# A change to a kernel

A Trainium2 kernel in raw Bass. Each change is traced through the code before it is run; then its result is given, and at the end why.

## The inputs

From the reference program:

~~~python
D_MODEL = 1024
BATCH = 1
SEQ = 512
DEPTH = 2
DEC_BATCH = 8
DEC_SEQ = 1
PAST_LEN = 2048
PAGE_SIZE = 128
N_A = DEPTH // 2
N_B = DEPTH - N_A
PLE_DIM = 256
EPS = 1e-6
GLA_HEADS = 4
GLA_DK = D_MODEL // 2
GLA_DV = D_MODEL
GLA_HK = GLA_DK // GLA_HEADS
GLA_HV = GLA_DV // GLA_HEADS
GATE_RANK = 16
GATE_NORM = 16.0
CHUNK = 64
GLA_IN = 2 * GLA_DK + 2 * GLA_DV + GATE_RANK
SB_HEADS = 16
SB_HD = D_MODEL // SB_HEADS
SB_WIDTH = SB_HEADS * SB_HD
Q_BLOCK = 128
SB_BIAS_INIT = -8.0
kernel_name = 'yoco_gla_stickbreaking_step'
_drawn_inputs = setup_inputs
def setup_inputs(seed: int = 0) -> dict:
    key = jax.random.key(seed)
    ks = jax.random.split(key, 24)
    n_pages = PAST_LEN // PAGE_SIZE
    n_pool = (DEC_BATCH * n_pages * 5) // 4
    def nrm(k, shape, scale=1.0):
        return jax.random.normal(k, shape, jnp.float32) * scale
    perm = jax.random.permutation(ks[5], n_pool)[:DEC_BATCH * n_pages]
    page_table = perm.reshape(DEC_BATCH, n_pages).astype(jnp.int32)
    return {
        'x_prompt': nrm(ks[0], (BATCH, SEQ, D_MODEL)),
        'x_sample': nrm(ks[1], (DEC_BATCH, DEC_SEQ, D_MODEL)),
        'state_gla': nrm(ks[2], (N_A, DEC_BATCH, GLA_HEADS, GLA_HK, GLA_HV), 0.3),
        'cache_k': nrm(ks[3], (n_pool, PAGE_SIZE, SB_HEADS, SB_HD)),
        'cache_v': nrm(ks[4], (n_pool, PAGE_SIZE, SB_HEADS, SB_HD)),
        'page_table': page_table,
        'p_prompt': nrm(ks[6], (DEPTH, BATCH, SEQ, PLE_DIM)),
        'p_sample': nrm(ks[7], (DEPTH, DEC_BATCH, DEC_SEQ, PLE_DIM)),
        'g_pre': 1.0 + nrm(ks[8], (DEPTH, D_MODEL), 0.05),
        'w_ple_gate': nrm(ks[9], (DEPTH, D_MODEL, D_MODEL), D_MODEL ** -0.5),
        'w_ple_up': nrm(ks[10], (DEPTH, PLE_DIM, D_MODEL), 0.5 * PLE_DIM ** -0.5),
        'g_ple': 1.0 + nrm(ks[11], (DEPTH, D_MODEL), 0.05),
        'gla_w_in': nrm(ks[12], (N_A, D_MODEL, GLA_IN), D_MODEL ** -0.5),
        'gla_w_gk2': nrm(ks[13], (N_A, GATE_RANK, GLA_DK), GATE_RANK ** -0.5),
        'gla_b_gk': nrm(ks[14], (N_A, GLA_DK), 0.1),
        'gla_g_out': 1.0 + nrm(ks[15], (N_A, GLA_HV), 0.05),
        'gla_w_out': nrm(ks[16], (N_A, GLA_DV, D_MODEL), 0.5 * GLA_DV ** -0.5),
        'g_kv': 1.0 + nrm(ks[17], (D_MODEL,), 0.05),
        'w_kv': nrm(ks[18], (D_MODEL, 2 * SB_WIDTH), D_MODEL ** -0.5),
        'sb_w_in': nrm(ks[19], (N_B, D_MODEL, 2 * SB_WIDTH), D_MODEL ** -0.5),
        'sb_bias': SB_BIAS_INIT + nrm(ks[22], (N_B, SB_HEADS), 0.3),
        'sb_w_out': nrm(ks[20], (N_B, SB_WIDTH, D_MODEL), 0.5 * SB_WIDTH ** -0.5),
        'g_final': 1.0 + nrm(ks[21], (D_MODEL,), 0.05),
    }
def setup_inputs(seed=0):
    import zlib
    import numpy as np
    out = dict(_drawn_inputs(seed))
    spreads = {}
    factors = {'cache_k': 8.0,
     'cache_v': 7.744,
     'g_ple': 8.0,
     'gla_g_out': 4.168,
     'sb_w_in': 8.0,
     'sb_bias': 8.0,
     'sb_w_out': 7.562}
    for name, (base, spread) in spreads.items():
        noise = np.random.default_rng([zlib.crc32(name.encode()), seed]).standard_normal(out[name].shape)
        drawn = base * np.exp(spread * noise) if base else spread * noise
        out[name] = __import__('jax').numpy.asarray(drawn.astype(out[name].dtype))
    for name, factor in factors.items():
        out[name] = (out[name] * factor).astype(out[name].dtype)
    return out
~~~

## The kernel

This version passes the check below. Parts that the changes do not touch are left out, as marked.

~~~python
import concourse.bass as bass
from concourse import mybir
from contextlib import ExitStack
F32 = mybir.dt.float32
F32R = mybir.dt.float32r
BF16 = mybir.dt.bfloat16
I32 = mybir.dt.int32
ALU = mybir.AluOpType
ACT = mybir.ActivationFunctionType
AX = mybir.AxisListType
P = 128
D = 1024
KT = D // P
NP_TOK = 512
NS = 8
T = NP_TOK + NS
H2 = T // 2
TB = NP_TOK // P
# ... lines 19 to 25 left out
SH, HD = 16, 64
NPG = 16
PAST = P * NPG
NPAGES = NS * NPG
# ... lines 30 to 39 left out
    _m += 1 if _name == "gk" else _n * _per
NJOBS = _j
WITH_SAMPLES = ("g1", "K", "V", "wo1", "ple1")
UNSPLIT = ("wo0", "ple0", "q1", "g1")
GFINAL, GOUT, BGK, NVEC = 40, 48, 50, 54
X_SETS = ("A", "B", "A", "B", "B", "B", "A")
X_GAIN = (0, GOUT, 16, 8, 32, None, 24)
X_SPLIT = (0, 4, 5, 6)
S_STAGES = (("qk", 8), ("v", 8), ("g", 8), ("wo", 8), ("up", 2), ("ple", 8), ("q1", 8))
S_BLOCKS = [(name, k) for name, n in S_STAGES for k in range(n)]
S_FIRST = {name: sum(n for _, n in S_STAGES[:i]) for i, (name, _) in enumerate(S_STAGES)}
S_DONE = {name: S_FIRST[name] + n for name, n in S_STAGES}
S_BANK = {"qk": 2, "v": 6, "g": 2, "wo": 5, "up": 6, "ple": 7, "q1": 5}
S_WIDE = S_FIRST["q1"]
NSB = len(S_BLOCKS)
PAGES_AT = {}
for _name, _c in (("v", (0, 0, 0, 2, 2, 2, 2, 2)), ("g", (2,) * 8), ("wo0", (5,) * 6 + (4,) * 2), ("ple0", (4,) * 8),
                  ("q1", (4,) * 8)):
    for _u in range(PHASES[_name][1]):
        PAGES_AT[PHASES[_name][0] + _u] = _c[_u]
PAGES_THROUGH = {}
_n = 0
for _j in range(PHASES["g1"][0]):
    _n = min(NPAGES, _n + PAGES_AT.get(_j, 0))
    PAGES_THROUGH[_j] = _n
# ... lines 65 to 71 stand in the diff
    SLOT_TURN.append(len(_before) + 1)
    SLOT_LAST.append(_before[-1] if _before else None)
QUAD = 4
PAIR_BUF, PAIR_TURN = {}, {}
for _p in range(1, NJOBS // 2):
    _first = PHASES[UNSPLIT[0]][0] // 2
    _native = _first <= _p < PHASES["K"][0] // 2
    PAIR_BUF[_p] = (1, 0, 2, 3)[(_p - _first) % 4] if _native else _p % 2
    PAIR_TURN[_p] = sum(b == PAIR_BUF[_p] for b in PAIR_BUF.values())
assert PHASES[UNSPLIT[0]][0] // 2 % 2 == 1
ZW = NPG * P + SH
ZBANKS = ((1, 256, (1,)), (0, 512, (0, 2)), (2, 512, (3,)))
ZB = {0: (0, 0), 2: (0, P), 1: (1, 0), 3: (2, 0)}
PSEG = {0: 0, 2: 128, 1: 512, 3: 768}
SEG = {0: 0, 2: 129, 1: 514, 3: 771}
NZ = P * (1 + 2 + 3 + 4)
AB = {0: (3, 0), 1: (4, 0), 3: (4, 384), 2: (1, 256)}
AO = {0: 0, 1: 512, 3: 896, 2: 1024}
def phase_of(job):
    for name, (j0, n, m0) in PHASES.items():
        if j0 <= job < j0 + n:
            return name
    raise ValueError(job)
def tiles_through(job):
    if job < PHASES["q"][0]:
# ... lines 97 to 105 left out
def pages_at(job):
    return range(PAGES_THROUGH.get(job - 1, 0), PAGES_THROUGH.get(job, NPAGES))
# ... lines 108 to 119 left out
QUADS = NPAGES // QUAD
PER_SAMPLE = NPG // QUAD
# ... lines 122 to 132 left out
def build(nc, x_prompt, x_sample, state_gla, cache_k, cache_v, page_table, p_prompt, p_sample,
# ... lines 134 to 136 left out
    with ExitStack() as ctx:
        top = [(nc.sbuf_base + 63) // 64 * 64]
        def at(name, shape, dt, offset):
            return nc.alloc_sbuf_tensor_at(name, shape, dt, offset=offset)
        def size(shape, dt=F32):
            n = 2 if dt == BF16 else 4
            for s in shape[1:]:
                n *= s
            return (n + 63) // 64 * 64
        def new(name, shape, dt=F32):
            t = at(name, shape, dt, top[0])
            top[0] += size(shape, dt)
            assert top[0] <= nc.sbuf_usable_end, (name, top[0] - nc.sbuf_usable_end)
            return t
        hT = new("hT", [P, KT, T])
# ... lines 152 to 157 left out
        work = new("work", [P, 4, T])
        sqacc = new("sqacc", [P, T])
        rstd = new("rstd", [P, T])
# ... lines 161 to 167 left out
        biasbc = new("biasbc", [P, SH])
        nbiasbc = new("nbiasbc", [P, SH])
        biascol = new("biascol", [P, 1])
        nbiascol = new("nbiascol", [P, 1])
        ptab = new("ptab", [1, NPAGES], I32)
# ... lines 173 to 177 left out
        slot = [new(f"slot{i}", [P, D]) for i in range(4)]
        off_zq = top[0]
        zs = new("zs", [P, ZW])
        zall = at("zall", [P, NPG, P], F32, off_zq)
        qb = new("qb", [P, 2, D])
        offA = top[0]
        xa_hi, xa_lo = new("xa_hi", [P, KT, T], F32R), new("xa_lo", [P, KT, T], F32R)
# ... lines 185 to 199 left out
        assert top[0] <= offA, top[0] - offA
        kmask = work[:, 2:4, :].rearrange("p a b -> p (a b)")[:, 0:NS * P].rearrange("p (b n) -> p b n", b=NS)
        top[0] = off_phase
        offB = off_phase
# ... lines 204 to 207 left out
        vtok = new("vtok", [P, TB, D])
        dec = new("dec", [P, GH, NCH])
        top[0] = off_s0 + size([P, TB, D]) + size([P, P])
# ... lines 211 to 216 left out
        kdtok = new("kdtok", [P, 2, TB, P])
        attT = new("attT", [P, 2, NP_TOK])
        off_states = top[0]
        states = new("states", [P, NCH, HV])
        gE, gD = ([at(f"{n}{i}", [P, NP_TOK], F32, off_states + (2 * i + e) * size([P, NP_TOK])) for i in range(2)]
                  for e, n in enumerate(("gE", "gD")))
        end_gla = top[0]
        xin = at("xin", [P, TB, D], F32, off_phase)
        vrows = at("vrows", [NVEC, P], F32, off_s0)
        s0 = at("s0", [P, NS * GH, HV], F32, off_s0)
        assert off_s0 + size([P, NS * GH, HV]) <= off_small
        w_up0 = at("w_up0", [P, 2, D], F32, off_phase + 2 * size([P, KT, T]))
        pT0 = at("pT0", [P, 2, NP_TOK], F32, off_small)
        oP = offA + size([P, KT, T])
        pin0 = at("pin0", [P, TB, PLE], F32, oP)
        xn = {1: at("xn1", [P, KT, T], F32, offA), 2: at("xn2", [P, KT, T], F32, offB), 3: at("xn3", [P, KT, T], F32, oP)}
        xb_hi, xb_lo = (at(n, [P, KT, T], F32R, offB + i * size([P, KT, T])) for i, n in enumerate(("xb_hi", "xb_lo")))
        top[0] = offA
        q1T = new("q1T", [P, KT, NP_TOK])
        K1T = new("K1T", [P, KT, T])
        assert top[0] <= off_phase
        top[0] = offB + 2 * size([P, KT, T])
        g1T = new("g1T", [P, KT, T])
        off_V1 = top[0]
        V1 = new("V1", [P, TB, D])
        assert end_gla <= nc.sbuf_usable_end
# ... lines 243 to 248 stand in the diff
        ps1 = at("ps1", [NS, PLE], F32, offA + size([P, TB, PLE]))
        ystage = at("ystage", [P, TB, D], F32, offB)
        ysrow = at("ysrow", [NS, D], F32, offB + size([P, TB, D]))
        bmask, ob = qb[:, 0, :], qb[:, 1, :]
        ssig = at("ssig", [P, PAST], F32, off_zq + size([P, ZW]))
        scum = at("scum", [P, PAST + 1], F32, off_V1)
# ... lines 255 to 261 stand in the diff
        sA = {name: bank[b][:, 0:HV] for name, b in S_BANK.items()}
        sB, sC = bank[3], bank[2]
        def chunk_bank(c):
            return bank[6 + c % 2][:, (c // 2 % 2) * HV:(c // 2 % 2 + 1) * HV]
        sems = {}
        def S(name):
            if name not in sems:
                sems[name] = ctx.enter_context(nc.semaphore(name))
            return sems[name]
        block = ctx.enter_context(nc.Block())
        def weight_pair_source(p):
            name = phase_of(2 * p)
            o = (2 * p - PHASES[name][0]) * P
            w, c0 = {"q": (gla_w_in[0], 0), "k": (gla_w_in[0], 512), "v": (gla_w_in[0], 1024),
                     "g": (gla_w_in[0], 2048), "wo0": (gla_w_out[0], 0), "ple0": (w_ple_gate[0], 0),
                     "q1": (sb_w_in[0], 0), "g1": (sb_w_in[0], D), "K": (w_kv, 0), "V": (w_kv, D),
                     "wo1": (sb_w_out[0], 0), "ple1": (w_ple_gate[1], 0)}[name]
            return w.rearrange("(k p) n -> p k n", p=P)[:, :, c0 + o:c0 + o + 2 * P]
        def raw_pair(p):
            return w_raw[:, p % 2, :].rearrange("p (k n) -> p k n", k=KT)
        def whole_view(j):
            return w_unsplit[PAIR_BUF[j // 2]].rearrange("p (k n) -> p k n", k=KT)[:, :, P * (j % 2):P * (j % 2 + 1)]
        def pair_buffer(p):
            return w_unsplit[PAIR_BUF[p]].rearrange("p (k n) -> p k n", k=KT)
        def split_views(j):
# ... lines 287 to 289 left out
        def tokens_of(x_set):
            return T if x_set >= 3 else NP_TOK
# ... lines 292 to 312 left out
        assert max(map(query_job, range(NS))) < PHASES["g1"][0]
        @block.sync
        def _(sp):
            for r0, n, v in ((0, 16, g_pre), (16, 16, g_ple), (32, 8, g_kv), (GFINAL, 8, g_final),
                             (GOUT, 2, gla_g_out), (BGK, 4, gla_b_gk)):
                flat = v if len(v.shape) == 1 else v.rearrange("a b -> (a b)")
                sp.dma_start(vrows[r0:r0 + n, :], flat.rearrange("(r c) -> r c", c=P)).then_inc(S("vec_in"), 16)
            sp.dma_start(biasrow[0:1, 0:SH], sb_bias).then_inc(S("bias_in"), 16)
            sp.wait_ge(S("s_zero"), 2)
            for g in range(GH):
                sp.dma_start(xs[SW * g:SW * g + NS, :], x_sample[:, 0, g * HV:(g + 1) * HV]).then_inc(S("xs_in"), 16)
            sp.dma_start(psS[0:NS, :], p_sample[0, :, 0, :]).then_inc(S("xs_in"), 16)
            def slot_free(e):
# ... lines 326 to 328 left out
                if before < NSB:
                    sp.wait_ge(S("s_used"), before + 1)
                elif before < NSB + NPAGES:
                    n = before - NSB
                    if on_act(n):
                        sp.wait_ge(S("k_act"), summed_by_act(n + 1))
                    else:
                        sp.wait_ge(S("k_used"), n + 1 - summed_by_act(n + 1))
                else:
                    sp.wait_ge(S("v_used"), (before - NSB - NPAGES) // QUAD + 1)
            def load_block(i):
                name, k = S_BLOCKS[i]
                w, c0 = {"qk": (gla_w_in[0], 0), "v": (gla_w_in[0], 1024), "g": (gla_w_in[0], 2048), "wo": (gla_w_out[0], 0),
                         "up": (w_ple_up[0], 0), "ple": (w_ple_gate[0], 0), "q1": (sb_w_in[0], 0)}[name]
                slot_free(i)
                sp.dma_start(slot[SLOT_OF[i]][:], w[k * P:(k + 1) * P, c0:c0 + D]).then_inc(S(f"slot_in{SLOT_OF[i]}"), 16)
            for i in range(S_FIRST["g"]):
                load_block(i)
                if i == 1:
                    sp.dma_start(w2[:, :], gla_w_gk2[0]).then_inc(S("w2_in"), 16)
                    sp.dma_start(ptab[0:1, :], page_table.rearrange("b n -> (b n)").rearrange("(o n) -> o n", o=1)).then_inc(S("ptab_in"), 16)
            sp.wait_ge(S("gcol_t"), 1)
            sp.dma_start(s0[:, :, :], state_gla[0].rearrange("b h k v -> k (b h) v")).then_inc(S("s0_in"), 16)
            for i in range(S_FIRST["g"], NSB):
                load_block(i)
            def load_page(n):
# ... lines 355 to 360 stand in the diff
            for n in range(2 * NPAGES):
                if n == FEW:
                    sp.wait_ge(S("o_mm"), GH)
                    sp.wait_ge(S("st_out"), 16 * GH)
                    sp.dma_start(w_up0[:, :, :], w_ple_up[0].rearrange("(k p) n -> p k n", p=P)).then_inc(S("up_in"), 16)
                load_page(n)
            sp.wait_ge(S("z_p"), len(ZBANKS) * SH)
            sp.dma_start(pin1[:, :, :], p_prompt[1, 0].rearrange("(b p) d -> p b d", p=P)).then_inc(S("p1_in"), 16)
            sp.dma_start(ps1[:, :], p_sample[1, :, 0, :]).then_inc(S("p1_in"), 16)
            for k in range(KT):
                sp.wait_ge(S("y_out"), k + 1)
                sp.dma_start(y_prompt[0].rearrange("(b p) d -> p b d", p=P)[:, :, k * P:(k + 1) * P],
                             ystage[:, :, k * P:(k + 1) * P]).then_inc(S("results"), 16)
            sp.dma_start(y_sample[:, 0, :], ysrow[:, :]).then_inc(S("results"), 16)
            sp.wait_ge(S("results"), 16 * (KT + 1))
            sp.wait_ge(S("st_out"), 16 * GH)
            sp.wait_ge(S("ss_out"), 16)
            sp.wait_ge(S("kv_ss"), 16 * 4)
            for e in range(4):
                sp.wait_ge(S(f"k_st{e}"), 16 * KT // 4)
            sp.wait_ge(S("v_st"), 16)
        @block.gpsimd
        def _(pool):
            own = Steps(pool, S("pool_steps"))
# ... lines 385 to 415 left out
            def sum_squares(n):
                pool.wait_ge(S("sq"), n + 1)
                if n % KT == 0:
# ... lines 419 to 421 left out
                    nc.gpsimd.tensor_copy(sqacc[:], work[:, n % 2, :]).then_inc(S("sq_added"), 1)
                else:
                    pool.wait_ge(S("sq_added"), n - 3 * KT)
                    nc.gpsimd.tensor_tensor(sqacc[:], sqacc[:], work[:, n % 2, :], ALU.add).then_inc(S("sq_added"), 1)
            def multiply_pages(job):
                for n in pages_at(job):
                    if on_pool(n):
                        s = SLOT_OF[NSB + n]
                        pool.wait_ge(S("qb_in"), n // NPG + 1)
                        pool.wait_ge(S(f"slot_in{s}"), 16 * SLOT_TURN[NSB + n])
                        nc.gpsimd.tensor_tensor(slot[s][:], slot[s][:], qb[:, (n // NPG) % 2, :],
# ... lines 433 to 441 left out
            part = bmask.rearrange("p (h d) -> p h d", d=HD)
            own.then(nc.gpsimd.affine_select(out=part, in_=part, compare_op=ALU.not_equal, fill=1.0, base=0,
                                             pattern=[[1, SH], [0, HD]], channel_multiplier=-1))
            own.then(nc.gpsimd.affine_select(out=part, in_=part, compare_op=ALU.not_equal, fill=1.0, base=32,
                                             pattern=[[1, SH], [0, HD]], channel_multiplier=-1))
            own.then(nc.gpsimd.affine_select(out=part, in_=part, compare_op=ALU.not_equal, fill=1.0, base=64,
                                             pattern=[[1, SH], [0, HD]], channel_multiplier=-1))
            nc.gpsimd.affine_select(out=part, in_=part, compare_op=ALU.not_equal, fill=1.0, base=96,
                                    pattern=[[1, SH], [0, HD]], channel_multiplier=-1).then_inc(S("bmask"), 1)
# ... lines 451 to 453 left out
        def _(act):
# ... lines 455 to 490 left out
            def square(n, src):
                if n >= 3 * KT + 2:
                    act.wait_ge(S("sq_added"), n - 3 * KT - 1)
                elif n >= 2:
                    act.wait_ge(S("sq_summed"), n - 1)
                nc.scalar.activation(work[:, n % 2, 0:tokens_of((0, 2, 3, 5, 6)[n // KT])], src, ACT.Square).then_inc(S("sq"), 1)
            def rms(i):
                if i < 3:
                    act.wait_ge(S("sq_summed"), KT * (i + 1))
                else:
                    act.wait_ge(S("ss_mm"), i - 2)
                if i < 2:
                    nc.scalar.activation(rstd[:, 0:NP_TOK], bank[7], ACT.Sqrt, bias=epsc[:], scale=1.0 / D).then_inc(S("r_sqrt"), 1)
                else:
                    nc.scalar.activation(halves(rstd[:]), pp[3][:, :, 0:H2], ACT.Sqrt,
                                         bias=epsc[:], scale=1.0 / D).then_inc(S("r_sqrt"), 1)
# ... lines 507 to 521 left out
            s_root(0, sC[:, 320:321], D)
            nc.scalar.copy(biasbc[:], sC[:, 416:416 + SH])
            nc.scalar.activation(nbiasbc[:], sC[:, 416:416 + SH], ACT.Copy, scale=-1.0)
# ... lines 525 to 557 left out
            s_root(2, sC[:, 320:321], D)
# ... lines 559 to 568 left out
            s_root(3, sC[:, 320:321], D)
# ... lines 570 to 574 left out
            def sum_page(job):
                for n in filter(on_act, pages_at(job - 1)):
                    act.wait_ge(S("k_mul_pool"), pool_pages(n + 1))
                    b = n // NPG
                    for h in range(SH):
                        part = slot[SLOT_OF[NSB + n]][:, h * HD:(h + 1) * HD]
                        ins = nc.scalar.activation(part, part, ACT.Copy,
                                                   accum_out=zall[:, n % NPG, b * SH + h:b * SH + h + 1])
# ... lines 583 to 587 left out
            def v_rows(u):
# ... lines 589 to 591 left out
                nc.scalar.copy(vtok[:, :, u * P:(u + 1) * P], bank[4].rearrange("p (b n) -> p b n", b=TB)).then_inc(S("v_out"), 1)
# ... lines 593 to 619 left out
            def o_copies(h):
# ... lines 621 to 626 left out
                nc.scalar.activation(work[:, 0, 0:NP_TOK], bank[6], ACT.Square)
                nc.scalar.activation(work[:, 1, 0:NP_TOK], bank[7], ACT.Square).then_inc(S("o_out"), 1)
# ... lines 629 to 632 left out
            for u in range(8):
# ... lines 634 to 640 left out
                sigmoid_tile(u, gT[:, u, :], work[:, 2 + u % 2, 0:NP_TOK])
# ... lines 642 to 681 left out
            for u in range(8):
# ... lines 683 to 687 left out
                sigmoid_tile(8 + u, work[:, 2 + u % 2, 0:NP_TOK], work[:, 2 + u % 2, 0:NP_TOK])
# ... lines 689 to 700 left out
            def kv_tile(t):
                u = t % 8
                dst = V1[:, :, u * P:(u + 1) * P]
# ... lines 704 to 708 left out
                nc.scalar.copy(dst, bank[4].rearrange("p (b n) -> p b n", b=TB))
# ... lines 710 to 716 left out
                if t % 4 == 3:
                    out = (k_sample if t < 8 else v_sample)[:, 0].rearrange("b h d -> b (h d)")
                    c0 = (u - 3) * P
                    act.dma_start(out[:, c0:c0 + 512], sqacc[0:NS, 0:512]).then_inc(S("kv_ss"), 16)
                if t == 15:
                    act.dma_start(v_prompt[0].rearrange("(b p) h d -> p b (h d)", p=P), V1[:, :, :]).then_inc(S("v_st"), 16)
            def sample_sigmoids(g):
                act.wait_ge(S("z_t"), g + 1)
                c = slice(g * 512, (g + 1) * 512)
                nc.scalar.activation(scum[:, c], bank[6 + g % 2], ACT.Sigmoid, bias=nbiascol[:], scale=-HD ** -0.5)
                nc.scalar.activation(ssig[:, c], bank[6 + g % 2], ACT.Sigmoid, bias=biascol[:],
                                     scale=HD ** -0.5).then_inc(S("s1_sig"), 1)
# ... lines 729 to 731 left out
            def head_sigmoids(h):
                if h >= 2:
                    act.wait_ge(S("at_t"), h - 1)
                for e, (bk, cols, blocks) in enumerate(ZBANKS):
                    act.wait_ge(S("z_p"), h * len(ZBANKS) + e + 1)
                    for q in blocks:
                        c0, n = ZB[q][1], (q + 1) * P
                        nc.scalar.activation(pcum[h % 2][:, SEG[q]:SEG[q] + n], bank[bk][:, c0:c0 + n], ACT.Sigmoid,
                                             bias=nbiasbc[:, h:h + 1], scale=-HD ** -0.5)
                    p0 = PSEG[blocks[0]]
                    nc.scalar.activation(psig[h % 2][:, p0:p0 + cols], bank[bk][:, 0:cols], ACT.Sigmoid,
                                         bias=biasbc[:, h:h + 1], scale=HD ** -0.5).then_inc(S("sig_p"), 1)
            for i in range(24):
                j = PHASES["g1"][0] + i
                if i < 8:
                    loads_at(j)
                    if i == 0:
                        sum_page(j)
                    act.wait_ge(S("evac"), tiles_through(j))
                    if i >= 2:
                        act.wait_ge(S("silu"), 8 + i - 1)
                    sigmoid_tile(16 + i, g1T[:, i, :], work[:, 2 + i % 2, :])
                    if i in (1, 2):
                        sample_sigmoids(2 * i - 2)
                        sample_sigmoids(2 * i - 1)
                    if i >= 4:
                        x_hi(4 * KT + 2 * i - 8, hT[:, 2 * i - 8, :])
                        x_hi(4 * KT + 2 * i - 7, hT[:, 2 * i - 7, :])
                    if i in (5, 6):
                        sample_weights_out(2 * i - 10)
                        sample_weights_out(2 * i - 9)
                if i >= 7:
                    split_hi(j + 1)
                if i >= KV_LAG + 8:
                    kv_tile(i - KV_LAG - 8)
            for t in range(16 - KV_LAG, 16):
                kv_tile(t)
            head_sigmoids(0)
            for h in range(SH):
                if h + 1 < SH:
                    head_sigmoids(h + 1)
            act.wait_ge(S("o_p"), SH)
            act.wait_ge(S("v_st"), 16)
            act.dma_start(w_up1[:, :, :], w_ple_up[1].rearrange("(k p) n -> p k n", p=P)).then_inc(S("up_in"), 16)
            act.wait_ge(S("so1_used"), NS)
            for i in range(KT):
                x_hi(5 * KT + i, g1T[:, i, :])
            for u in range(8):
                j = PHASES["wo1"][0] + u
                split_hi(j + 1)
                act.wait_ge(S("evac"), tiles_through(j))
                if u == 0:
                    for c in range(2):
                        embedding(c, 3 + c, pT1, bank[4 + c])
                        nc.scalar.copy(pT1[:, c, NP_TOK:T], bank[6 + c][:, 0:NS]).then_inc(S("p_out"), 1)
                x_hi(6 * KT + u, hT[:, u, :])
                square(3 * KT + u, hT[:, u, :])
            for u in range(8):
                j = PHASES["ple1"][0] + u
                split_hi(j + 1)
                if u == 0:
                    rms(3)
                act.wait_ge(S("evac"), tiles_through(j))
                sigmoid_tile(24 + u, work[:, 2 + u % 2, :], work[:, 2 + u % 2, :])
                act.wait_ge(S("h_new"), 8 + u + 1)
                square(4 * KT + u, hT[:, u, :])
            rms(4)
            for k in range(KT):
                act.wait_ge(S("yt_t"), k + 1)
                nc.scalar.copy(ystage[:, :, k * P:(k + 1) * P], bank[4 + k % 2].rearrange("p (b n) -> p b n", b=TB))
                nc.scalar.copy(ysrow[:, k * P:(k + 1) * P], bank[6 + k % 2][0:NS, 0:P]).then_inc(S("y_out"), 1)
        @block.vector
        def _(dve):
# ... lines 805 to 829 left out
            def recip(i):
                dve.wait_ge(S("r_sqrt"), i + 1)
                t = NP_TOK if i < 2 else T
# ... lines 833 to 845 left out
            nc.vector.tensor_copy(biasrow[0:1, SH:P].rearrange("o (b h) -> o b h", h=SH),
                                  biasrow[0:1, 0:SH].unsqueeze(1).to_broadcast([1, NS - 1, SH])).then_inc(S("bias_row"), 1)
# ... lines 848 to 930 left out
            normed(PHASES["v"][0], work[:, 2, :])
            dve.wait_ge(S("s_t"), 5)
            s_stationary(hsB, 8)
            nc.vector.tensor_copy(hT[:, :, NP_TOK:T].rearrange("p (g v) t -> p v g t", v=SV),
                                  by_feature(sB[:, 0:HV])[:, :, :, 0:NS]).then_inc(S("s_h"), 1)
            s_recip(3)
            def score_pages(job, part=0, parts=1):
                pages = pages_at(job - 1)
                for n in pages[len(pages) * part // parts:len(pages) * (part + 1) // parts]:
                    if on_act(n):
                        continue
                    at, b = slot[SLOT_OF[NSB + n]][:], n // NPG
                    if on_pool(n):
                        dve.wait_ge(S("k_mul_pool"), pool_pages(n + 1))
                    else:
                        dve.wait_ge(S("qb_in"), b + 1)
                        dve.wait_ge(S(f"slot_in{SLOT_OF[NSB + n]}"), 16 * SLOT_TURN[NSB + n])
                        own.then(nc.vector.tensor_tensor(at, at, qb[:, b % 2, :], ALU.mult))
                    nc.vector.tensor_reduce(zall[:, n % NPG, b * SH:(b + 1) * SH], at.rearrange("p (h d) -> p h d", d=HD),
# ... lines 950 to 966 left out
            for u in range(1, 8):
# ... lines 968 to 971 left out
                normed(j, work[:, 2 + u % 2, :])
# ... lines 973 to 1005 left out
            attm = attmask[:].bitcast(I32).unsqueeze(1).to_broadcast([P, TB, P])
            dve.wait_ge(S("att_zero"), 1)
            for u in range(8):
# ... lines 1009 to 1014 left out
                nc.vector.tensor_tensor(gT[:, u, :], gT[:, u, :], work[:, 2 + u % 2, 0:NP_TOK], ALU.mult).then_inc(S("silu"), 1)
                if u % 2 == 0:
                    dve.wait_ge(S("att_mm"), h + 1)
                    nc.vector.copy_predicated(attT[:, h % 2, :].rearrange("p (b n) -> p b n", b=TB), attm,
                                              bank[5].rearrange("p (b n) -> p b n", b=TB)).then_inc(S("att_out"), 1)
# ... lines 1020 to 1027 left out
            def add_gated(j, u, n, done):
                t = T if wide(j) else NP_TOK
                g = work[:, 2 + u % 2, 0:t]
                normed(j, work[:, 2 + u % 2, :])
# ... lines 1032 to 1056 left out
            def sample_rows(b):
                dve.wait_ge(S("v_used"), (b + 1) * PER_SAMPLE)
# ... lines 1059 to 1067 left out
            for i in range(24):
# ... lines 1069 to 1073 left out
                done = quad // PER_SAMPLE - 1 if quad > 0 and quad % PER_SAMPLE == 0 else None
                if done is not None:
                    sample_rows(done)
                if i < 8:
# ... lines 1078 to 1082 left out
                    nc.vector.tensor_tensor(g1T[:, u, :], g1T[:, u, :], work[:, 2 + u % 2, :], ALU.mult).then_inc(S("silu"), 1)
                elif i < 16:
                    normed(j, K1T[:, u, :])
                else:
                    if u >= 2:
                        dve.wait_ge(S("kv_t"), 8 + u - 1)
                    normed(j, work[:, 2 + u % 2, :])
# ... lines 1090 to 1092 left out
                    sample_gate(done)
                if i == 3:
                    nc.vector.memset(scum[:, PAST:PAST + 1], 1.0)
                    dve.wait_ge(S("s1_sig"), 4)
                    own.then(nc.vector.tensor_tensor_scan(scum[:, PAST - 1::-1], scum[:, PAST - 1::-1],
                                                          ones[:, 0:1].to_broadcast([P, PAST]), 1.0, ALU.mult, ALU.mult))
                    nc.vector.tensor_tensor(ssig[:], ssig[:], scum[:, 1:PAST + 1], ALU.mult).then_inc(S("a_s"), 1)
            for i in range(2):
                for q in range(TB):
                    c = SEG[q] + (q + 1) * P
                    own.did(nc.vector.memset(pcum[i][:, c:c + 1], 1.0))
            def head_products(h):
                A, C = psig[h % 2], pcum[h % 2]
                for e, (_, _, blocks) in enumerate(ZBANKS):
                    dve.wait_ge(S("sig_p"), h * len(ZBANKS) + e + 1)
                    for q in blocks:
                        n, s = (q + 1) * P, SEG[q]
                        rev = C[:, s + n - 1:s - 1:-1] if s else C[:, n - 1::-1]
                        own.did(nc.vector.tensor_tensor_scan(rev, rev, ones[:, 0:1].to_broadcast([P, n]), 1.0,
                                                             ALU.mult, ALU.mult))
                own.wait()
                for q in range(TB):
                    n, s = (q + 1) * P, SEG[q]
                    a = A[:, PSEG[q]:PSEG[q] + n]
# ... lines 1117 to 1130 stand in the diff
                quad = 16 + h
                if quad % PER_SAMPLE == 0:
                    sample_rows(quad // PER_SAMPLE - 1)
                if h % 2 == 0 and h:
                    gate_pair(h // 2 - 1)
                head_weights(h)
                if quad % PER_SAMPLE == 0:
                    sample_gate(quad // PER_SAMPLE - 1)
                if h + 1 < SH:
                    head_products(h + 1)
            gate_pair(SH // 2 - 1)
            sample_rows(NS - 1)
            sample_gate(NS - 1)
            for i in range(KT):
                x_lo(5 * KT + i, g1T[:, i, :])
            for u in range(8):
                j = PHASES["wo1"][0] + u
                split_lo(j + 1)
                add_residual(j, u)
                x_lo(6 * KT + u, hT[:, u, :])
            for u in range(8):
                j = PHASES["ple1"][0] + u
                split_lo(j + 1)
                if u == 0:
# ... lines 1155 to 1157 left out
            for k in range(KT):
                if k >= 2:
                    dve.wait_ge(S("yt_t"), k - 1)
                nc.vector.scalar_tensor_tensor(work[:, 2 + k % 2, :], hT[:, k, :], gcol[:, GFINAL + k:GFINAL + k + 1],
                                               rstd[:], ALU.mult, ALU.mult).then_inc(S("y_t"), 1)
        @block.tensor
        def _(pe):
# ... lines 1165 to 1175 left out
            def s_rows(name, hs):
                n = dict(S_STAGES)[name]
                out = sA[name]
                for k in range(n):
                    i = S_FIRST[name] + k
                    pe.wait_ge(S(f"slot_in{SLOT_OF[i]}"), 16 * SLOT_TURN[i])
                    w = slot[SLOT_OF[i]]
                    x = pTs[:, k, :] if name == "up" else hs[:, k % SV, SW * (k // SV):SW * (k // SV + 1)]
                    for g in range(GH):
# ... lines 1185 to 1189 left out
                        last = nc.tensor.matmul(dst, x, cols, start=(k == 0), stop=(k == n - 1), skip_group_check=True)
# ... lines 1191 to 1249 left out
            def add_squares(i, k):
# ... lines 1251 to 1254 left out
                sq, flags = work[:, n % 2, :], dict(start=(k == 0), stop=(k == KT - 1))
                if i < 2:
                    nc.tensor.matmul(bank[7], ones[:], sq[:, 0:NP_TOK], **flags).then_inc(S("sq_summed"), 1)
# ... lines 1258 to 1260 left out
                last.then_inc(S("sq_summed"), 1)
# ... lines 1262 to 1267 left out
            def token_major(src, done, samples=True):
                for b in range(TB):
                    last = nc.tensor.transpose(bank[4][:, b * P:(b + 1) * P], src[:, b * P:(b + 1) * P], ident[:])
                if samples:
                    last = nc.tensor.transpose(bank[5][0:NS, 0:P], src[:, NP_TOK:T], ident[:])
# ... lines 1273 to 1294 left out
            nc.tensor.matmul(sC[:, 416:416 + SH], ones[0:1, :], biasrow[0:1, 0:SH], start=True, stop=True)
# ... lines 1296 to 1298 left out
            for k in range(KT):
                if k >= 3:
                    pe.wait_ge(S("x_T"), k - 2)
                for b in range(TB):
# ... lines 1303 to 1345 left out
            def s_attend(b):
# ... lines 1347 to 1349 left out
                for h in range(GH):
                    last = nc.tensor.matmul(sB[SW * h:SW * (h + 1), HV:2 * HV], qmask[:, h, b, :], s0[:, b * GH + h, :],
                                            start=(b == 0), stop=(b == NS - 1), skip_group_check=True)
# ... lines 1353 to 1383 left out
            def v_tile(u):
# ... lines 1385 to 1387 left out
                token_major(work[:, 2 + u % 2, :], S("v_t"), samples=False)
# ... lines 1389 to 1395 left out
            def gla_scores(h):
# ... lines 1397 to 1401 left out
                for b in range(TB):
# ... lines 1403 to 1406 left out
                for b in range(TB):
# ... lines 1408 to 1420 left out
            def gla_output(h):
                pe.wait_ge(S("att_out"), h + 1)
                pe.wait_ge(S("st_step"), (h + 1) * NCH)
                for vt in range(2):
                    for b in range(TB):
                        nc.tensor.matmul(bank[6 + vt][:, b * P:(b + 1) * P],
                                         vtok[:, b, h * HV + vt * P:h * HV + (vt + 1) * P],
                                         attT[:, h % 2, b * P:(b + 1) * P], start=(b == 0), stop=False, skip_group_check=True)
                    for c in range(1, NCH):
                        last = nc.tensor.matmul(bank[6 + vt][:, c * CH:(c + 1) * CH],
                                                states[:, c - 1, vt * P:(vt + 1) * P],
                                                qT[:, h, c * CH:(c + 1) * CH], start=False, stop=(c == NCH - 1),
                                                skip_group_check=True)
                last.then_inc(S("o_mm"), 1)
            def gla_square_sum(h):
                pe.wait_ge(S("o_out"), h + 1)
                pe.wait_ge(S("kd_out"), min(h + 2, GH))
                for vt in range(2):
                    last = nc.tensor.matmul(bank[4], ones[:], work[:, vt, 0:NP_TOK], start=(vt == 0), stop=(vt == 1))
# ... lines 1440 to 1454 left out
            def embedded(pin, c, bk):
                for b in range(TB):
                    last = nc.tensor.transpose(bank[bk][:, b * P:(b + 1) * P], pin[:, b, c * P:(c + 1) * P], ident[:])
# ... lines 1458 to 1486 left out
                queries_at(PHASES["q1"][0] + u)
            def kv_transposes(t):
                pe.wait_ge(S("evac"), PHASES["K"][2] + t + 1)
                if t:
                    pe.wait_ge(S("kv_out"), t)
                token_major(K1T[:, t, :] if t < 8 else work[:, 2 + t % 2, :], S("kv_t"))
            def sample_scores_back(g):
                if g == 0:
                    pe.wait_ge(S("k_used"), NPAGES - summed_by_act(NPAGES))
                    pe.wait_ge(S("k_act"), summed_by_act(NPAGES))
                    pe.wait_ge(S("r_sqrt"), 3)
                if g >= 2:
                    pe.wait_ge(S("s1_sig"), g - 1)
                for c in range(4):
                    last = nc.tensor.transpose(bank[6 + g % 2][:, c * P:(c + 1) * P], zall[:, g * 4 + c, :], ident[:])
                last.then_inc(S("z_t"), 1)
            def sample_weights_back(g):
                if g == 0:
                    pe.wait_ge(S("a_s"), 1)
                if g >= 2:
                    pe.wait_ge(S("zs_out"), g - 1)
                for c in range(4):
                    j = g * 4 + c
                    last = nc.tensor.transpose(bank[6 + g % 2][:, c * P:(c + 1) * P], ssig[:, j * P:(j + 1) * P], ident[:])
# ... lines 1511 to 1516 stand in the diff
                    for q in blocks:
                        c0, n = ZB[q][1], (q + 1) * P
                        nc.tensor.matmul(bank[bk][:, c0 + n - P:c0 + n], identb[:], maskneg[:],
                                         start=(q != 2), stop=False, skip_group_check=True)
                    for q in blocks:
                        c0, n = ZB[q][1], (q + 1) * P
                        last = nc.tensor.matmul(bank[bk][:, c0:c0 + n], q1T[r:r + HD, i, q * P:(q + 1) * P],
                                                K1T[r:r + HD, i, 0:n], start=False, stop=True, skip_group_check=True)
                    last.then_inc(S("z_p"), 1)
            def weights_back(h):
                pe.wait_ge(S("a_p"), h + 1)
                if h:
                    pe.wait_ge(S("at_out"), h)
                for kb in (0, 1, 3, 2):
                    bk, c0 = AB[kb]
                    if bk == ZBANKS[0][0] and h + 1 < SH:
                        pe.wait_ge(S("sig_p"), (h + 1) * len(ZBANKS) + 1)
                    for q in range(kb, TB):
# ... lines 1535 to 1550 stand in the diff
                e0 = NSB + NPAGES + m0
                for e in range(e0, e0 + QUAD):
                    pe.wait_ge(S(f"slot_in{SLOT_OF[e]}"), 16 * SLOT_TURN[e])
                if j0 == 0 and b:
                    pe.wait_ge(S("so1_used"), b)
                for t in range(2):
                    for g in range(QUAD):
                        c = (j0 + g) * P + b * SH
                        last = nc.tensor.matmul(pp[3][32 * g:32 * g + 32, t, :], zs[:, c:c + 32],
                                                slot[SLOT_OF[e0 + g]][:, t * 512:(t + 1) * 512],
                                                start=(j0 == 0), stop=(j0 == NPG - QUAD), skip_group_check=True)
                last.then_inc(S("v_used"), 1)
            def sample_features(b):
                pe.wait_ge(S("ob"), b + 1)
                for i in range(KT):
                    last = nc.tensor.matmul(bank[6][:, i:i + 1], ob[:, i * P:(i + 1) * P], ones[:, 0:1], start=True, stop=True)
                last.then_inc(S("sf_mm"), 1)
            pe.wait_ge(S("qb_in"), NS)
            for i in range(24):
                product(PHASES["g1"][0] + i, (4 if i >= 8 else 3) * KT, wait_x=(i == 8))
                if i in (1, 2):
                    sample_scores_back(2 * i - 2)
                    sample_scores_back(2 * i - 1)
                if i in (5, 6):
                    sample_weights_back(2 * i - 10)
                    sample_weights_back(2 * i - 9)
                if i == 8:
                    pe.wait_ge(S("zs_out"), 4)
                    pe.wait_ge(S("zs_pad"), 1)
                if i >= 8:
                    if i > 8 and (i - 8) % PER_SAMPLE == 0:
                        sample_features((i - 8) // PER_SAMPLE - 1)
                    value_quad(QUAD * (i - 8))
                if i >= KV_LAG + 8:
                    kv_transposes(i - KV_LAG - 8)
            for t in range(16 - KV_LAG, 16):
                kv_transposes(t)
            scores(0)
            pe.wait_ge(S("kv_out"), 16)
# ... lines 1590 to 1603 stand in the diff
            pe.wait_ge(S("u1_out"), KT)
            for c in range(2):
                embedded(pin1, c, 4 + c)
                nc.tensor.transpose(bank[6 + c][:, 0:NS], ps1[:, c * P:(c + 1) * P],
                                    ident[0:NS, 0:NS]).then_inc(S("pt"), 1)
            for u in range(8):
                product(PHASES["wo1"][0] + u, 5 * KT, wait_x=(u == 0))
            up_tile1(0)
            for u in range(8):
                product(PHASES["ple1"][0] + u, 6 * KT, wait_x=(u == 0))
                if u:
                    up_tile1(u)
                else:
                    square_sum(3)
            square_sum(4)
            for k in range(KT):
                pe.wait_ge(S("y_t"), k + 1)
                if k >= 2:
                    pe.wait_ge(S("y_out"), k - 1)
                src = work[:, 2 + k % 2, :]
                for b in range(TB):
                    nc.tensor.transpose(bank[4 + k % 2][:, b * P:(b + 1) * P], src[:, b * P:(b + 1) * P], ident[:])
                nc.tensor.transpose(bank[6 + k % 2][0:NS, 0:P], src[:, NP_TOK:T], ident[:]).then_inc(S("yt_t"), 1)
KV_LAG = 1
_INS = ['x_prompt', 'x_sample', 'state_gla', 'cache_k', 'cache_v', 'page_table', 'p_prompt', 'p_sample',
# ... lines 1629 to 1632 left out
def kernel(**inputs):
# ... lines 1634 to 1639 left out
    for name in _INS:
        a = _np.ascontiguousarray(inputs[name])
        arrays[f"in_{name}_dram"] = a
        args.append(nc.dram_tensor(f"in_{name}_dram", a.shape, _mybir.dt.from_np(a.dtype), kind="ExternalInput").ap())
    for i, shape in enumerate(_OUTS):
        args.append(nc.dram_tensor(f"out_{i}_dram", shape, F32, kind="ExternalOutput").ap())
# ... lines 1646 to 1648 left out
~~~

## The check

Each version is built for the chip and then run in the instruction-level simulator with its race detector on. The run must end, and the outputs must be finite and agree with the reference within bounds. A version can fail by a data race, a semaphore race, a deadlock, NaN or inf, wrong values, a read of memory that it has not written, or a refusal by the build. The simulator fills memory that was never written with NaN and refuses most reads of bytes that still belong to an earlier tile. The race detector takes semaphore waits and drains, with what follows from them, as order. Queue order serves between TensorE's matmuls and transposes, except in the row-tile case below; on another engine it does not order a compute instruction's write after an earlier compute instruction's read, whatever the distance. It also counts as data races, when nothing orders them, two engines on one PSUM bank and 32-partition quadrant, reads included; two matmuls from different row tiles of one tiling mode into one bank and quadrant; and two Pool instructions in which different Q7 cores both read or both write the same 16 partitions, the cores being counted from each operand's start partition. A wait on an engine's compute instruction covers its earlier compute instructions. Most reads of SBUF or PSUM bytes last written under another tensor's name are refused, padding included.

## Change 1, to the kernel above

~~~diff
--- before.py
+++ after.py
@@ -65,7 +65,9 @@
 assert _n == NPAGES
 FEW = PAGES_THROUGH[PHASES["wo0"][0] - 1]
 SLOT_OF = [i % 8 if i < S_WIDE else (i - S_WIDE) % 4 for i in range(NSB)]
-SLOT_OF += [n % 4 if n < FEW else (4, 5, 6, 0, 1, 2, 3)[(n - FEW) % 7] for n in range(2 * NPAGES)]
+SLOT_OF += [n % 4 if n < FEW else (4, 5, 6, 0, 1, 2, 3)[(n - FEW) % 7] for n in range(NPAGES + NPAGES // 2)]
+_next = [SLOT_OF[-7 + i] for i in range(7)] + [8]
+SLOT_OF += [_next[n % 8] for n in range(NPAGES // 2)]
 SLOT_TURN, SLOT_LAST = [], []
 for _e, _s in enumerate(SLOT_OF):
     _before = [i for i in range(_e) if SLOT_OF[i] == _s]
@@ -243,6 +245,7 @@
         off_slots = nc.sbuf_usable_end // 64 * 64 - 4 * D * 4
         assert off_slots >= off_gla and off_slots + D * 4 >= top[0]
         slot += [at(f"slot{4 + i}", [P, D], F32, off_slots + (1 + i) % 4 * D * 4) for i in range(4)]
+        slot.append(work[:, 0:2, :].rearrange("p a b -> p (a b)")[:, 0:D])
         w_up1 = at("w_up1", [P, 2, D], F32, off_V1)
         pT1 = at("pT1", [P, 2, T], F32, off_V1 + size([P, 2, D]))
         pin1 = at("pin1", [P, TB, PLE], F32, offA)
@@ -255,7 +258,8 @@
         pz = size([P, NZ + 4])
         psig = [at(f"psig{i}", [P, NZ], F32, offB + i * pz) for i in range(2)]
         pcum = [at(f"pcum{i}", [P, NZ + 4], F32, offB + (2 + i) * pz) for i in range(2)]
-        pat = at("pat", [P, NZ], F32, offB + 4 * pz)
+        pat = [at(f"pat{i}", [P, NZ], F32, offB + (4 + i) * pz) for i in range(2)]
+        assert 6 * pz <= 2 * size([P, KT, T])
         w_unsplit = [w_raw[:, 0, :], w_raw[:, 1, :]] + [at(f"w_unsplit{i}", [P, 2048], F32, off_split + i * 8192)[:] for i in range(2)]
         pp = [ctx.enter_context(nc.psum_tensor(f"pp{i}", [P, 2, 512], F32)) for i in range(4)]
         bank = [pp[i // 2][:, i % 2, :] for i in range(8)]
@@ -355,6 +359,8 @@
                 idx = sp.value_load(ptab[0:1, n % NPAGES:n % NPAGES + 1], min_val=0, max_val=cache_k.shape[0] - 1)
                 slot_free(NSB + n)
                 s = SLOT_OF[NSB + n]
+                if s == 8 and SLOT_TURN[NSB + n] == 1:
+                    sp.wait_ge(S("sq_summed"), 3 * KT)
                 src = cache_k if n < NPAGES else cache_v
                 sp.dma_start(slot[s][:], src[bass.ds(idx, 1)].rearrange("o t h d -> (o t) (h d)")).then_inc(S(f"slot_in{s}"), 16)
             sp.wait_ge(S("ptab_in"), 16)
@@ -1117,14 +1123,14 @@
                     last = nc.vector.tensor_tensor(a, a, C[:, s + 1:s + n + 1], ALU.mult)
                 last.then_inc(S("a_p"), 1)
             def gate_pair(i):
-                dve.wait_ge(S("o_p"), 2 * i + 2)
+                dve.wait_ge(S("o_p"), i + 1)
                 nc.vector.tensor_tensor(g1T[:, i, 0:NP_TOK], bank[5], g1T[:, i, 0:NP_TOK], ALU.mult).then_inc(S("u1_out"), 1)
             def head_weights(h):
                 dve.wait_ge(S("at_t"), h + 1)
-                if h:
-                    dve.wait_ge(S("o_p"), h)
+                if h >= 2:
+                    dve.wait_ge(S("o_p"), h // 2)
                 for bk, b0, c0, n in ((3, 0, 0, 512), (4, 0, 512, 512), (1, 256, 1024, 256)):
-                    last = nc.vector.tensor_copy(pat[:, c0:c0 + n], bank[bk][:, b0:b0 + n])
+                    last = nc.vector.tensor_copy(pat[h % 2][:, c0:c0 + n], bank[bk][:, b0:b0 + n])
                 last.then_inc(S("at_out"), 1)
             head_products(0)
             for h in range(SH):
@@ -1511,6 +1517,8 @@
                 last.then_inc(S("a_t"), 1)
             def scores(h):
                 i, r = h // 2, (h % 2) * HD
+                if h >= 2:
+                    pe.wait_ge(S("at_out"), h - 1)
                 for e, (bk, _, blocks) in enumerate(ZBANKS):
                     if h:
                         pe.wait_ge(S("sig_p"), (h - 1) * len(ZBANKS) + e + 1)
@@ -1535,16 +1543,17 @@
                         last = nc.tensor.transpose(bank[bk][:, c0 + (q - kb) * P:c0 + (q - kb + 1) * P],
                                                    psig[h % 2][:, PSEG[q] + kb * P:PSEG[q] + (kb + 1) * P], ident[:])
                 last.then_inc(S("at_t"), 1)
-            def values(h):
-                r = (h % 2) * HD
-                pe.wait_ge(S("at_out"), h + 1)
-                if h >= 2 and h % 2 == 0:
-                    pe.wait_ge(S("u1_out"), h // 2)
+            def values(i):
+                pe.wait_ge(S("at_out"), 2 * i + 2)
+                if i:
+                    pe.wait_ge(S("u1_out"), i)
                 for kb in range(TB):
                     n = (TB - kb) * P
-                    last = nc.tensor.matmul(bank[5][r:r + HD, kb * P:NP_TOK], V1[:, kb, h * HD:(h + 1) * HD],
-                                            pat[:, AO[kb]:AO[kb] + n], start=(kb == 0), stop=(kb == TB - 1),
-                                            skip_group_check=True)
+                    for e in range(2):
+                        h, r = 2 * i + e, e * HD
+                        last = nc.tensor.matmul(bank[5][r:r + HD, kb * P:NP_TOK], V1[:, kb, h * HD:(h + 1) * HD],
+                                                pat[e][:, AO[kb]:AO[kb] + n], start=(kb == 0), stop=(kb == TB - 1),
+                                                skip_group_check=True)
                 last.then_inc(S("o_p"), 1)
             def value_quad(m0):
                 b, j0 = m0 // NPG, m0 % NPG
@@ -1590,14 +1599,15 @@
             for h in range(SH):
                 if h + 1 < SH:
                     scores(h + 1)
+                if (15 + h) % PER_SAMPLE == 0:
+                    value_quad(QUAD * (15 + h))
                 weights_back(h)
                 if (16 + h) % PER_SAMPLE == 0:
                     sample_features((16 + h) // PER_SAMPLE - 1)
-                    values(h)
-                    value_quad(QUAD * (16 + h))
                 else:
                     value_quad(QUAD * (16 + h))
-                    values(h)
+                if h % 2:
+                    values(h // 2)
             sample_features(NS - 1)
             pe.wait_ge(S("so1_used"), NS)
             pe.wait_ge(S("p1_in"), 32)
~~~

### Trace

1. The diff, hunk by hunk.
 - SLOT_OF: the last 64 value pages (n = 192..255) rotate over eight slots, namely the previous seven and index 8.
 - slot[8] becomes a view of `work[:, 0:2, :]`, flattened and cut to 1024 columns.
 - `pat` becomes two tiles in the offB region, with a size assert.
 - `load_page` gains a wait on `sq_summed` for the first load into slot 8.
 - `gate_pair` waits `o_p` at i + 1. `head_weights` waits `o_p` at h // 2 from h = 2 and writes `pat[h % 2]`.
 - `scores(h)` gains a wait on `at_out` at h - 1 for h >= 2.
 - `values` now takes a pair i, issues both heads into bank 5, and increments `o_p` once per pair.
 - The PE head loop moves quads 16, 20, 24 and 28 to the next head and calls `values(h // 2)` on odd h.

2. Slot table. After n = 191 the last seven entries of SLOT_OF are one full turn of the seven slots, oldest first. `_next` appends 8, so pages 192..198 reuse the seven in age order and n = 199 is the first page in slot 8. SLOT_TURN and SLOT_LAST are recomputed from SLOT_OF, so the `slot_in8` thresholds are 16, 32 and so on. The top of `slot_free`, which handles a slot with no previous user, is left out; slots 0 to 7 have such first uses too.

3. Is slot 8 free when its first DMA lands? Row 0 and row 1 of `work` hold squares written by `square` and, in the GLA part, by `o_copies`. `sp.wait_ge(S("sq_summed"), 3 * KT)` waits for 24 PE sums, so the third set of squares has been read; the GLA square sums come earlier on PE. The printed uses of `work` from g1 to V are rows 2 and 3. The bodies of `sample_rows` and `sample_gate` are left out. The next printed writer is `square(3 * KT + u, ...)` in wo1, after ACT waits for `evac` of a wo1 product, which PE issues after every value quad. Write after read is ordered there. The tensor name stays `work`, so both uses carry one name.

4. Space for `pat1`. NZ = 1280, so pz is 1284 * 4 = 5136 bytes, rounded to 5184. Six take 31104. Two [P, 8, 520] fp32 tiles take 33280. The assert holds. `pat1` lies at 25920..31040 inside the xb_lo half, last read by K and V products. Its first write follows `at_t` 2, later on PE than those products. Afterwards `x_lo(5 * KT + i, ...)` rewrites the half on DVE, behind `gate_pair(7)`, whose wait `o_p` 8 covers the last values matmul.

5. Bank 1 is shared: scores take columns 0..255, transposes columns 256..511. Does `scores(h + 1)` collide with DVE's copy for head h - 1? The old order was given by `values(h - 1)`. The new wait makes `scores(2)` wait `at_out` 1, `scores(8)` wait 7 and `scores(15)` wait 14, so the preceding copy is complete in each case. `scores(1)` has no copy before it. Closed.

6. Bank 5 with interleaved heads: for kb = 0 the e = 0 matmul starts on partitions 0..63 and e = 1 on 64..127. The Trainium skill's PSUM page says that a first matmul clears written-bits over the bank and only the quadrants it writes. The two groups are therefore independent, and kb = 1..3 accumulate. Contraction is over 128 partitions in both, so there are not different row tiles. `values(i)` waits `u1_out` i, which orders it after `gate_pair(i - 1)`.

7. Reuse of `pat[h % 2]`: head 2 waits `o_p` 1, meaning pair 0 is done. Heads 3, 8 and 15 wait 1, 4 and 7. Each covers the pair that read that buffer. Closed by `dve.wait_ge(S("o_p"), h // 2)`.

8. The head loop by hand.
 - PE h = 0: scores(1), weights_back(0), sample_features(3).
 - PE h = 1: scores(2) after `at_out` 1; quad 16 after `so1_used` 4; weights_back(1); quad 17; values(0) after `at_out` 2.
 - DVE h = 0 does sample_rows(3) on `v_used` 16, head_weights(0), sample_gate(3), head_products(1). The printed waits that feed PE's h = 1 are met.
 - Middle: PE h = 3 issues quad 19 and then values(1). DVE h = 4 waits `v_used` 20, then `o_p` 2. PE h = 5 issues quad 20 after `so1_used` 5, from the gate step after head_weights(4), then quad 21.
 - Last: PE h = 13 issues quads 28 and 29, h = 14 quad 30, h = 15 quad 31 and values(7). Quads 16..31 each occur once and in order. PE and DVE do not block each other in the loop.

9. Who else waits on `o_p`? Its meaning has changed from heads to pairs, so every consumer counts. The producer is the single `last.then_inc(S("o_p"), 1)` at the end of `values`, called for h = 1, 3, ..., 15. That is eight calls and a final value of 8. The old calls made 16, and the old exact waits 2 * i + 2 and h match those increments alone. The DVE waits were rewritten and peak at 8 in `gate_pair(7)`.
 ACT, after its head sigmoids, still executes `act.wait_ge(S("o_p"), SH)`. SH comes from `SH, HD = 16, 64`. The diff does not touch that line. It asks for 16 where the semaphore stops at 8.

10. Consequence. ACT never passes that wait, so it does not issue the `w_up1` load, nor `x_hi(5 * KT + i, ...)`, nor any later evacuation. PE gets past `u1_out` 8 and the `pin1` transposes, then `product(PHASES["wo1"][0], 5 * KT, wait_x=True)` needs the hi parts that ACT would write. DVE waits in wo1 on PE, and SP waits on `y_out` 1, which ACT increments at the very end. No printed instruction can raise `o_p` further, so the state is permanent on every schedule.

11. Weighing. The one certain fault is the ACT wait for 16 against a count of 8. Slot 8 in `work` is the riskiest new access, yet its printed accesses are ordered by `sq_summed` and `evac`. The bank 1 and bank 5 changes hold. The forecast is that the run goes through the stick-breaking heads and then stops, with ACT waiting for ever on `o_p`.

Verdict before the run: it deadlocks (chance of passing: 3 in 100).

### Result

The version deadlocked.

~~~text
DeadlockException: Deadlock detected!
simulate(): machine quiescent with 52 timeline(s) still parked — deadlock:
  core 0 I-11207: parked on SemWait { wait: SyncWait { sync_type: semaphore, id: 218, ant_name: Some("x_ready"), wait_mode: sem_ge_imm, wait_value: Some(17), wait_reg: None }, receive_overhead_ns: 29 }
  core 0 I-11226
~~~

## Trying a fix

Step 9 found it: ACT asks `o_p` for SH = 16, where `values` now stops at 8. The wait for `x_ready` at 17 (I-11207) is likely wo1's stalled `product` of step 10; the message is cut at I-11226. ACT's threshold has to count pairs.

~~~diff
--- before.py
+++ after.py
@@ -777,5 +777,5 @@
                 if h + 1 < SH:
                     head_sigmoids(h + 1)
-            act.wait_ge(S("o_p"), SH)
+            act.wait_ge(S("o_p"), SH // 2)
             act.wait_ge(S("v_st"), 16)
             act.dma_start(w_up1[:, :, :], w_ple_up[1].rearrange("(k p) n -> p k n", p=P)).then_inc(S("up_in"), 16)
~~~

Eight pair calls bring `o_p` to exactly 8, and the eighth increment follows the last read of `V1`, so the `w_up1` load stays ordered and ACT goes on to feed wo1. No space or other count changes. The tail after the heads now runs for the first time, and left-out bodies such as `sample_rows` might touch rows 0 and 1 of `work` while slot 8 holds pages. The printed accesses are ordered, so a pass is likelier. Chance of passing: 82 in 100.

The patched version passed the check.

The pass confirms that eight pair increments satisfy ACT's rescaled wait and that the tail after the heads completes; the patched version was not run on a chip. The patch cures the fault and gives up no overlap or part of the change. The reading of `x_ready` in the try leans on left-out lines, and no run tested a hunk of change 1 alone.

## Why change 1 failed

The rule comes from the code: a wait must ask for no more increments than the program makes. In the kernel before the change, ACT's line was right because `values` ran once per head, 16 times. A chip would hang too, since nothing else printed raises `o_p`; the Trainium skill's page on debugging hangs lists unsatisfiable semaphore waits as a cause. That is not run.

The trace in hindsight. Step 9 decided it by listing the printed consumers of `o_p`, the one outside the diff included. In step 10, "DVE waits in wo1 on PE" rests on the left-out bodies of `x_lo` and `add_residual`; DVE may stop earlier, in `x_lo`, and the message does not decide this. Steps 2 and 3 noted that `slot_free`, `sample_rows` and `sample_gate` are partly or wholly left out. Step 8's placing of the `so1_used` increment in the gate step rests on such lines too. The patched version keeps slot 8 in `work`, the second `pat` tile, the bank 1 wait and the paired bank 5 groups, so the check accepts them together.

To carry over. When a change makes a semaphore count pairs where it counted single items, list every wait on that semaphore on all engines, including those outside the diff, and compare each value with the new total of increments and with those that can come before that wait.
